# Weight staging pool reopened with a different depth before the last Mamba item, and the transposes of the scan output moved into the following chunk

A Trainium2 kernel in Tile, reviewed for correctness before it was run.

## The reference

~~~python
import jax, jax.numpy as jnp
from jax import lax
import numpy as np
D_MODEL = 1024
BATCH = 1
SEQ = 2048
DEPTH = 2
N_A_LAYERS = DEPTH // 2
N_B_LAYERS = DEPTH - N_A_LAYERS
SSM_EXPAND = 2
D_INNER = SSM_EXPAND * D_MODEL
SSM_HEAD_DIM = 64
SSM_HEADS = D_INNER // SSM_HEAD_DIM
SSM_GROUPS = 4
SSM_STATE = 128
CONV_WIDTH = 4
CHUNK = 256
CONV_DIM = D_INNER + 2 * SSM_GROUPS * SSM_STATE
SSM_IN_DIM = D_INNER + CONV_DIM + SSM_HEADS
MLA_HEADS = 16
QK_NOPE = 64
QK_ROPE = 32
V_HEAD = 64
Q_LORA = 384
KV_LORA = 256
ROPE_BASE = 10000.0
Q_BLOCK = 128
MLA_IN_DIM = Q_LORA + MLA_HEADS * V_HEAD
EPS = 1e-6
kernel_name = "yoco_mamba2_mla_hybrid"
def rms_norm(x, g):
    xf = x.astype(jnp.float32)
    y = xf * lax.rsqrt(jnp.mean(xf * xf, axis=-1, keepdims=True) + EPS)
    return (y * g.astype(jnp.float32)).astype(x.dtype)
def rope_tables(positions):
    inv = ROPE_BASE ** (-jnp.arange(0, QK_ROPE, 2, dtype=jnp.float32) / QK_ROPE)
    ang = positions.astype(jnp.float32)[..., None] * inv
    return jnp.cos(ang), jnp.sin(ang)
def apply_rope(x, cos, sin):
    x1, x2 = jnp.split(x.astype(jnp.float32), 2, axis=-1)
    out = jnp.concatenate([x1 * cos - x2 * sin, x1 * sin + x2 * cos], axis=-1)
    return out.astype(x.dtype)
def causal_depthwise_conv(u, w, b):
    K = w.shape[0]
    S = u.shape[1]
    up = jnp.pad(u, ((0, 0), (K - 1, 0), (0, 0)))
    out = b
    for k in range(K):
        out = out + up[:, k:k + S, :] * w[k]
    return out
def ssd_chunked_scan(xh, dt, A, Bm, Cm):
    Bsz, S, H, P = xh.shape
    G, N = Bm.shape[2], Bm.shape[3]
    Hg = H // G
    nc = -(-S // CHUNK)
    pad = nc * CHUNK - S
    def chunkify(t):
        t = jnp.pad(t, [(0, 0), (0, pad)] + [(0, 0)] * (t.ndim - 2))
        t = t.reshape((Bsz, nc, CHUNK) + t.shape[2:])
        return jnp.moveaxis(t, 1, 0)
    xc = chunkify(xh.reshape(Bsz, S, G, Hg, P))
    dtc = chunkify(dt.reshape(Bsz, S, G, Hg))
    Bc = chunkify(Bm)
    Cc = chunkify(Cm)
    A_g = A.reshape(G, Hg)
    causal = jnp.tril(jnp.ones((CHUNK, CHUNK), dtype=bool))[None, :, :, None, None]
    def step(state, inp):
        x_c, dt_c, B_c, C_c = inp
        cum = jnp.cumsum(dt_c * A_g, axis=1)
        seg = cum[:, :, None] - cum[:, None, :]
        L = jnp.exp(jnp.where(causal, seg, -jnp.inf))
        CB = jnp.einsum('btgn,bsgn->btsg', C_c, B_c)
        y_intra = jnp.einsum('btsg,btsgh,bsgh,bsghp->btghp', CB, L, dt_c, x_c)
        y_inter = jnp.einsum('btgn,bghpn,btgh->btghp', C_c, state, jnp.exp(cum))
        w_end = jnp.exp(cum[:, -1:] - cum) * dt_c
        new_state = state * jnp.exp(cum[:, -1])[..., None, None] + \
            jnp.einsum('bsgn,bsgh,bsghp->bghpn', B_c, w_end, x_c)
        return new_state, y_intra + y_inter
    state0 = jnp.zeros((Bsz, G, Hg, P, N), jnp.float32)
    _, yc = lax.scan(step, state0, (xc, dtc, Bc, Cc))
    return jnp.moveaxis(yc, 0, 1).reshape(Bsz, nc * CHUNK, H, P)[:, :S]
def mamba2_mixer(h, w_in, conv_w, conv_b, dt_bias, A_log, D_skip, g_out, w_out):
    Bsz, S, _ = h.shape
    proj = h @ w_in
    z, xBC, dt_raw = jnp.split(proj, [D_INNER, D_INNER + CONV_DIM], axis=-1)
    xBC = jax.nn.silu(causal_depthwise_conv(xBC, conv_w, conv_b))
    xs, Bm, Cm = jnp.split(xBC, [D_INNER, D_INNER + SSM_GROUPS * SSM_STATE], axis=-1)
    dt = jax.nn.softplus((dt_raw + dt_bias).astype(jnp.float32))
    A = -jnp.exp(A_log.astype(jnp.float32))
    xh = xs.reshape(Bsz, S, SSM_HEADS, SSM_HEAD_DIM).astype(jnp.float32)
    y = ssd_chunked_scan(
        xh, dt, A,
        Bm.reshape(Bsz, S, SSM_GROUPS, SSM_STATE).astype(jnp.float32),
        Cm.reshape(Bsz, S, SSM_GROUPS, SSM_STATE).astype(jnp.float32))
    y = y + D_skip.astype(jnp.float32)[:, None] * xh
    y = y.reshape(Bsz, S, D_INNER) * jax.nn.silu(z.astype(jnp.float32))
    y = y.reshape(Bsz, S, SSM_GROUPS, D_INNER // SSM_GROUPS)
    y = y * lax.rsqrt(jnp.mean(y * y, axis=-1, keepdims=True) + EPS)
    y = y.reshape(Bsz, S, D_INNER) * g_out.astype(jnp.float32)
    return y.astype(h.dtype) @ w_out
def mla_shared_kv(h, g_kv_in, w_dkv, g_ckv, w_ukv, cos, sin):
    Bsz, S, _ = h.shape
    hn = rms_norm(h, g_kv_in)
    ckv, k_rope = jnp.split(hn @ w_dkv, [KV_LORA], axis=-1)
    ckv = rms_norm(ckv, g_ckv)
    kv = (ckv @ w_ukv).reshape(Bsz, S, MLA_HEADS, QK_NOPE + V_HEAD)
    k_nope, v = jnp.split(kv, [QK_NOPE], axis=-1)
    k_rope = apply_rope(k_rope, cos, sin)
    return k_nope, k_rope, v
def causal_block_attention(q_nope, q_rope, k_nope, k_rope, v):
    S = q_nope.shape[1]
    scale = (QK_NOPE + QK_ROPE) ** -0.5
    local = jnp.arange(Q_BLOCK)
    outs = []
    for i in range(S // Q_BLOCK):
        q0 = i * Q_BLOCK
        kv_len = q0 + Q_BLOCK
        s = jnp.einsum('bqhd,bkhd->bhqk', q_nope[:, q0:kv_len], k_nope[:, :kv_len]) + \
            jnp.einsum('bqhr,bkr->bhqk', q_rope[:, q0:kv_len], k_rope[:, :kv_len])
        s = s.astype(jnp.float32) * scale
        mask = (q0 + local)[:, None] >= jnp.arange(kv_len)[None, :]
        p = jax.nn.softmax(jnp.where(mask, s, -jnp.inf), axis=-1).astype(v.dtype)
        outs.append(jnp.einsum('bhqk,bkhd->bqhd', p, v[:, :kv_len]))
    return jnp.concatenate(outs, axis=1)
def mla_mixer(h, k_nope, k_rope, v, cos, sin, w_in, g_q, w_uq, w_out):
    Bsz, S, _ = h.shape
    cq, gate = jnp.split(h @ w_in, [Q_LORA], axis=-1)
    q = (rms_norm(cq, g_q) @ w_uq).reshape(Bsz, S, MLA_HEADS, QK_NOPE + QK_ROPE)
    q_nope, q_rope = jnp.split(q, [QK_NOPE], axis=-1)
    q_rope = apply_rope(q_rope, cos[:, :, None, :], sin[:, :, None, :])
    o = causal_block_attention(q_nope, q_rope, k_nope, k_rope, v)
    o = o.reshape(Bsz, S, MLA_HEADS * V_HEAD) * jax.nn.silu(gate)
    return o @ w_out
def setup_inputs(seed: int = 0) -> dict:
    key = jax.random.key(seed)
    ks = jax.random.split(key, 24)
    f32 = jnp.float32
    def nrm(k, shape, fan_in):
        return jax.random.normal(k, shape, f32) * (fan_in ** -0.5)
    def gain(k, shape):
        return 1.0 + 0.01 * jax.random.normal(k, shape, f32)
    x = jax.random.normal(ks[0], (BATCH, SEQ, D_MODEL), f32)
    offset = jax.random.randint(ks[1], (BATCH, 1), 0, 4096, dtype=jnp.int32)
    positions = offset + jnp.arange(SEQ, dtype=jnp.int32)[None, :]
    g_pre = gain(ks[2], (DEPTH, D_MODEL))
    ssm_w_in = nrm(ks[3], (N_A_LAYERS, D_MODEL, SSM_IN_DIM), D_MODEL)
    ssm_conv_w = nrm(ks[4], (N_A_LAYERS, CONV_WIDTH, CONV_DIM), CONV_WIDTH)
    ssm_conv_b = 0.01 * jax.random.normal(ks[5], (N_A_LAYERS, CONV_DIM), f32)
    dt0 = jnp.exp(jax.random.uniform(ks[6], (N_A_LAYERS, SSM_HEADS), f32,
                                     np.log(1e-3), np.log(1e-1)))
    ssm_dt_bias = dt0 + jnp.log(-jnp.expm1(-dt0))
    ssm_A_log = jnp.log(jax.random.uniform(ks[7], (N_A_LAYERS, SSM_HEADS), f32, 1.0, 16.0))
    ssm_D = 1.0 + 0.1 * jax.random.normal(ks[8], (N_A_LAYERS, SSM_HEADS), f32)
    ssm_g_out = gain(ks[9], (N_A_LAYERS, D_INNER))
    ssm_w_out = nrm(ks[10], (N_A_LAYERS, D_INNER, D_MODEL), D_INNER)
    kv_g_in = gain(ks[11], (D_MODEL,))
    kv_w_down = nrm(ks[12], (D_MODEL, KV_LORA + QK_ROPE), D_MODEL)
    kv_g_latent = gain(ks[13], (KV_LORA,))
    kv_w_up = nrm(ks[14], (KV_LORA, MLA_HEADS * (QK_NOPE + V_HEAD)), KV_LORA)
    mla_w_in = nrm(ks[15], (N_B_LAYERS, D_MODEL, MLA_IN_DIM), D_MODEL)
    mla_g_q = gain(ks[16], (N_B_LAYERS, Q_LORA))
    mla_w_uq = nrm(ks[17], (N_B_LAYERS, Q_LORA, MLA_HEADS * (QK_NOPE + QK_ROPE)), Q_LORA)
    mla_w_out = nrm(ks[18], (N_B_LAYERS, MLA_HEADS * V_HEAD, D_MODEL), MLA_HEADS * V_HEAD)
    g_final = gain(ks[19], (D_MODEL,))
    return {
        'x': x, 'positions': positions, 'g_pre': g_pre,
        'ssm_w_in': ssm_w_in, 'ssm_conv_w': ssm_conv_w, 'ssm_conv_b': ssm_conv_b,
        'ssm_dt_bias': ssm_dt_bias, 'ssm_A_log': ssm_A_log, 'ssm_D': ssm_D,
        'ssm_g_out': ssm_g_out, 'ssm_w_out': ssm_w_out,
        'kv_g_in': kv_g_in, 'kv_w_down': kv_w_down, 'kv_g_latent': kv_g_latent, 'kv_w_up': kv_w_up,
        'mla_w_in': mla_w_in, 'mla_g_q': mla_g_q, 'mla_w_uq': mla_w_uq, 'mla_w_out': mla_w_out,
        'g_final': g_final,
    }
def reference(x, positions, g_pre, ssm_w_in, ssm_conv_w, ssm_conv_b, ssm_dt_bias, ssm_A_log,
              ssm_D, ssm_g_out, ssm_w_out, kv_g_in, kv_w_down, kv_g_latent, kv_w_up,
              mla_w_in, mla_g_q, mla_w_uq, mla_w_out, g_final):
    cos, sin = rope_tables(positions)
    h = x
    shared_kv = None
    for l in range(DEPTH):
        hn = rms_norm(h, g_pre[l])
        if l < N_A_LAYERS:
            h = h + mamba2_mixer(hn, ssm_w_in[l], ssm_conv_w[l], ssm_conv_b[l], ssm_dt_bias[l],
                                 ssm_A_log[l], ssm_D[l], ssm_g_out[l], ssm_w_out[l])
        else:
            if shared_kv is None:
                shared_kv = mla_shared_kv(h, kv_g_in, kv_w_down, kv_g_latent, kv_w_up, cos, sin)
            k_nope, k_rope, v = shared_kv
            j = l - N_A_LAYERS
            h = h + mla_mixer(hn, k_nope, k_rope, v, cos, sin,
                              mla_w_in[j], mla_g_q[j], mla_w_uq[j], mla_w_out[j])
    return rms_norm(h, g_final)
_drawn_inputs = setup_inputs
def setup_inputs(seed=0):
    import zlib
    import numpy as np
    out = dict(_drawn_inputs(seed))
    spreads = {}
    factors = {'g_pre': 5.167,
     'ssm_conv_b': 5.359,
     'ssm_g_out': 8.0,
     'kv_g_in': 8.0,
     'kv_g_latent': 8.0,
     'mla_g_q': 8.0,
     'g_final': 181.584,
     'ssm_D': 26.908}
    for name, (base, spread) in spreads.items():
        noise = np.random.default_rng([zlib.crc32(name.encode()), seed]).standard_normal(out[name].shape)
        drawn = base * np.exp(spread * noise) if base else spread * noise
        out[name] = __import__('jax').numpy.asarray(drawn.astype(out[name].dtype))
    for name, factor in factors.items():
        out[name] = (out[name] * factor).astype(out[name].dtype)
    return out
~~~

## The kernel before

This version passed the check below.

Parts that the change does not touch are left out, as marked.

~~~python
from contextlib import ExitStack
from itertools import zip_longest
import numpy as np
import concourse.bass as bass
import concourse.tile as tile
from concourse import mybir
from concourse._compat import with_exitstack
F32 = mybir.dt.float32
F32R = mybir.dt.float32r
BF16 = mybir.dt.bfloat16
F16 = mybir.dt.float16
I32 = mybir.dt.int32
AF = mybir.ActivationFunctionType
ALU = mybir.AluOpType
AX = mybir.AxisListType
PSUM = bass.MemoryType.PSUM
DRAM = bass.MemoryType.DRAM
P = 128
T = 2048
D = 1024
DI = 2048
G = 4
H = 32
NH = 16
EPS = 1e-6
TB = 512
NB = T // TB
KD = D // P
NEG = -1.0e30
WRAW = 3
WSP = 6
AHEAD = 10
UPS = (0, 1, 2, 3, 6, 4, 5)
NP = 24
SZ = 4
EV0 = ['big', 'Xp', 'big', 'Sp', 'wsp']
EV1 = ['big', 'yT', 'Xp', 'big', 'Sp']
LAG = 20
DEPTH = 2
CREDIT = (
# ... lines 41 to 45 left out
MAGIC = 12582912.0
PSCALE = 32768.0
TINY = 2.0 ** -100
TWO_PI = 6.283185307179586
PI_LO = 3.1415925
INV = [
# ... lines 52 to 56 left out
PACKED = (("ident", P), ("triu", P), ("mask", P), ("g0", KD), ("go", 16), ("cw", 96), ("cb", 24),
          ("g1", KD), ("gk", KD), ("gkl", 2), ("gqs", 3), ("inv", 1),
          ("dtb", H), ("ea", H), ("Dsk", H))
PACK = sum(n for _, n in PACKED)
C1, C2, C3 = 6.28125, 1.93500518798828125e-3, 3.01991598196e-7
class Net:
    def __init__(self, tc, a):
        self.tc, self.nc, self.a = tc, tc.nc, a
        self.n = 0
        self.raws, self.turn = ["y", "Xd"], False
    def name(self, s):
        self.n += 1
        return f"{s}_{self.n}"
    def t(self, pool, tag, shape, dt=F32, bufs=None):
        return pool.tile(shape, dt, name=self.name(tag), tag=tag, bufs=bufs)
    def mm3(self, out, l_hi, l_lo, r_hi, r_lo, start, stop):
        mm = self.nc.tensor.matmul
        mm(out, l_hi, r_hi, start=start, stop=False)
        mm(out, l_hi, r_lo, start=False, stop=False)
        mm(out, l_lo, r_hi, start=False, stop=stop)
    def sweep(self, nk, banks, weights, product, evacuate):
        ni, w = len(banks), {}
        order = [(k, i) for i in range(ni) for k in (0, 1)]
        order += [(k, i) for k in range(2, nk - 2) for i in range(ni)]
        order += [(k, i) for i in range(ni) for k in (nk - 2, nk - 1)]
        for n, (k, i) in enumerate(order):
# ... lines 83 to 87 left out
            if n % ni == ni - 1:
                yield
    def split(self, hi, lo, src, scale=None):
        nc = self.nc
        if scale is None:
            nc.scalar.activation(hi, src, AF.Copy)
            nc.vector.tensor_tensor(lo, src, hi.bitcast(F32), ALU.subtract)
        else:
            nc.scalar.activation(hi, src, AF.Copy, scale=scale)
            nc.vector.scalar_tensor_tensor(lo, src, scale, hi.bitcast(F32), ALU.mult, ALU.subtract)
    def pair16(self, hi, lo, src, scale=1.0):
        self.nc.scalar.activation(hi, src, AF.Copy, scale=scale)
        self.nc.vector.scalar_tensor_tensor(lo, src, scale, hi, ALU.mult, ALU.subtract)
    def raw(self, late):
        if not late:
            return self.t(self.wp, "wraw", [P, TB], bufs=WRAW)
        self.raws = self.raws[::-1]
        return self.t(self.sp, self.raws[0], [P, TB], bufs=2)
    def wunit(self, src, n, scale=None, late=False):
        with self.tc.high_priority(AHEAD):
            raw = self.raw(late)
            self.nc.sync.dma_start(raw[:, :n], src)
            if late:
                self.turn = not self.turn
                w = [self.t(self.sp, f"st{2 * self.turn + i}", [P, TB], F32R, bufs=1) for i in range(2)]
            else:
                u = self.t(self.wp, "wsp", [P, 2, TB], F32R, bufs=WSP)
                w = [u[:, i, :] for i in range(2)]
            self.split(w[0][:, :n], w[1][:, :n], raw[:, :n], scale)
        return w
    def powers(self, ss, n, up, down):
        v = self.nc.vector
        ps = self.t(self.pp, "tr", [P, TB], bufs=4)
        self.nc.tensor.matmul(ps[:, :n], self.ones, ss, start=True, stop=True)
        x = self.t(self.sm, "pwx", [P, 4])[:, :n]
        v.tensor_scalar(x, ps[:, :n], 1e-30, None, ALU.max)
# ... lines 124 to 131 left out
    def w_in(self, kind, g, k):
# ... lines 133 to 136 left out
        return w[:, c0:c0 + 512]
    def scan(self, g, kinds, place, hold=False):
        nc = self.nc
        ss = self.t(self.sm, "ss", [P, 3, 4], bufs=2)
        for kind in kinds:
            per = 4 if kind == 0 else 2
            for i in range(KD // per):
                x = place(kind)
                n = D // per
# ... lines 146 to 164 left out
    def settle(self):
        for d, u in self.owed:
            self.nc.sync.dma_start(d, u)
        self.owed = []
    def wpair(self, b, kind, g, k, w):
        if k in w:
            return w.pop(k)
        nc, n = self.nc, 256 if kind == 0 else 512
        with self.tc.high_priority(AHEAD):
            u = self.t(self.wp, "wsp", [P, 2, 2, n], F16, bufs=WSP)
            d = self.wi_d[kind][g, k // 2]
            if b == 0:
                raws = []
                for j in range(2):
                    raw = self.held.pop((kind, g, k + j), None)
                    if raw is None:
                        raw = self.t(self.wp, "wraw", [P, TB], bufs=WRAW)[:, :n]
                        nc.sync.dma_start(raw.rearrange("p (n c) -> p n c", n=2) if kind == 0 else raw,
                                          self.w_in(kind, g, k + j))
                    raws.append(raw)
                self.settle()
                for j, raw in enumerate(raws):
                    self.pair16(u[:, j, 0], u[:, j, 1], raw, self.up[:, g, kind:kind + 1])
                self.owed.append((d, u))
            else:
                self.settle()
# ... lines 191 to 210 left out
    def rows_rms(self, tiles, junk, width):
        nc = self.nc
        ms = self.t(self.sm, "ms", [P, 4])
        for i, (x, j) in enumerate(zip(tiles, junk)):
            nc.scalar.activation(j, x, AF.Square, scale=float(width) ** -0.5,
                                 accum_out=ms[:, i:i + 1])
        return self.rsqrt(self.sm, ms[:, :len(tiles)], len(tiles))
    def transposed(self, tiles, k, tag="tr"):
        ps = self.t(self.pp, tag, [P, TB], bufs=4)
        for i, x in enumerate(tiles):
            self.nc.tensor.transpose(ps[:, i * P:(i + 1) * P], x[:, k * P:(k + 1) * P], self.ident)
        return ps
    def constants(self, cp):
        nc, a = self.nc, self.a
        self.pack = cp.tile([P, PACK], F32, name="pack")
        self.idb = cp.tile([P, P], BF16, name="idb")
        self.mk = cp.tile([P, 2 * P], BF16, name="mk")
        at = 0
        for name, n in PACKED:
            setattr(self, name, self.pack[:, at:at + n])
            at += n
    def layer_constants(self, cp):
        nc, a = self.nc, self.a
        nc.sync.dma_start(self.pack, a["c_pack"])
        wdt = self.t(self.wp, "wraw", [P, TB], bufs=WRAW)[:, :KD * H]
        nc.sync.dma_start(wdt.rearrange("p (k c) -> p k c", k=KD),
                          a["ssm_w_in"][:, DI + 3072:].rearrange("(k p) c -> p k c", p=P))
        self.ones_r = cp.tile([P, P], F32R, name="ones")
        self.ones = self.ones_r.bitcast(F32)
        nc.vector.memset(self.ones, 1.0)
        self.halo = cp.tile([P, 24, 3], F32, name="halo")
        nc.vector.memset(self.halo, 0.0)
        self.halfpi = cp.tile([P, 1], F32, name="halfpi")
        nc.vector.memset(self.halfpi, TWO_PI / 4)
        nc.vector.memset(self.mk[:, P:], NEG)
        self.wdt = cp.tile([P, KD, 2, H], F16, name="wdt")
        self.up, self.down = (cp.tile([P, G, 3], F32, name=n) for n in ("up", "down"))
        self.half = cp.tile([P, G], F32, name="half")
        self.xdown = cp.tile([P, 1], F32, name="xdown")
        self.wss, self.gou = (cp.tile([P, n], F32, name=m) for m, n in (("wss", 32), ("gou", 16)))
        self.wod = cp.tile([P, 1], F32, name="wod")
        self.dtdown = cp.tile([P, 1], F32, name="dtdown")
        ss = self.t(self.sm, "ss", [P, 3, 4], bufs=2)[:, 0, :2]
        junk = self.t(self.sp, "yt", [P, D], BF16, bufs=2)
        nc.scalar.activation(junk[:, :KD], self.g0, AF.Square, accum_out=ss[:, 0:1])
        nc.scalar.activation(junk[:, :KD * H], wdt, AF.Square, accum_out=ss[:, 1:2])
        up, down = (self.t(self.sm, n, [P, 2], bufs=1) for n in ("up0", "down0"))
        self.powers(ss, 2, up, down)
        nc.vector.tensor_scalar(self.xdown, down[:, 0:1], 32.0, None, ALU.mult)
        nc.vector.tensor_scalar(self.dtdown, down[:, 1:2], self.xdown, None, ALU.mult)
        nc.vector.tensor_scalar(self.g0, self.g0, up[:, 0:1], 1.0 / 32, ALU.mult, ALU.mult)
        self.pair16(self.wdt[:, :, 0], self.wdt[:, :, 1], wdt.rearrange("p (k c) -> p k c", k=KD), up[:, 1:2])
        nc.vector.tensor_scalar(self.cw, self.cw, 0.5, None, ALU.mult)
        nc.vector.tensor_scalar(self.cb, self.cb, 0.5, None, ALU.mult)
        nc.vector.tensor_scalar(self.gqs, self.gqs, 96.0 ** -0.5, None, ALU.mult)
        nc.scalar.activation(self.ea, self.ea, AF.Exp)
        nc.vector.tensor_copy(self.idb, self.ident)
        nc.vector.tensor_copy(self.mk[:, 0:P], self.mask)
    def layers(self):
        with ExitStack() as ctx:
            tc = self.tc
            early = ExitStack()
            self.hh = early.enter_context(tc.tile_pool(name="hh", bufs=8, side="right"))
            self.wp = ctx.enter_context(tc.tile_pool(name="wp", bufs=4))
            self.sp = ctx.enter_context(tc.tile_pool(name="sp", bufs=2))
            cp = ctx.enter_context(tc.tile_pool(name="fc", bufs=1))
            self.fd = ctx.enter_context(tc.tile_pool(name="fd", bufs=2, space=DRAM))
            self.mamba(cp)
            self.mla(early)
    def mamba(self, cp):
        nc = self.nc
        self.state = [None] * G
        self.xn, self.xT, self.dtv, self.conv, self.sz, self.yT, self.rr, self.hs = {}, {}, {}, {}, {}, {}, {}, {}
        items = [(b, g) for b in range(NB) for g in range(G)]
        self.load_x(0, self.a["x"][0:TB])
        self.layer_constants(cp)
        self.held, self.owed = {}, []
        first = [self.t(self.sp, "big", [P, D], bufs=2) for _ in range(2)]
        first += [self.t(self.hh, "hs", [P, D], bufs=4) for _ in range(4)]
        first += [self.t(self.sp, "yT", [P, D], bufs=4) for _ in range(4)]
        def later(kind):
            return self.t(self.hh, "hx", [P, D], bufs=4)
        def together(*parts):
            for group in zip_longest(*parts):
                yield
        hold = self.scan(0, (0,), lambda kind: first.pop(0), True)
        rest = [self.scan(0, (kind,), lambda kind: first.pop(0), True) for kind in (1, 2)]
        ahead = self.scan(1, (0, 1, 2), later)
        for part in (hold, self.prep(0, self.g0), rest[0], self.steps(0), together(self.xbc(0, 0), rest[1]),
                     together(self.zgate(0, 0), ahead)):
            for _ in part:
                pass
        for n, (b, g) in enumerate(items):
            parts, total = [], 0
            if n:
                parts.append(self.outp(*items[n - 1]))
                total += 8
            if n + 1 < len(items):
                parts += [self.xbc(*items[n + 1]), self.zgate(*items[n + 1])]
                total += 24
            else:
                parts.append(self.mla_gate(0, 0))
                total += 8
            if b == 0 and g < 2:
                parts.append(self.scan(g + 2, (0, 1, 2), later))
                total += 11
            if g == G - 2 and b + 1 < NB:
# ... lines 318 to 329 left out
                        next(scan, None)
                        done += 1
            for _ in scan:
                pass
        self.tail = self.outp(*items[-1])
    def value_scale(self):
        nc, v = self.nc, self.nc.vector
        for n in range(2):
            cs = slice(1024 + n * 512, 1536 + n * 512)
            raw = [self.t(self.wp, "wraw", [P, TB], bufs=WRAW) for _ in range(2)]
            u = self.t(self.wp, "wsp", [P, 2, TB], F32R, bufs=WSP)
            for k in range(2):
                nc.sync.dma_start(raw[k], self.a["kv_w_up"][k * P:(k + 1) * P, cs])
                nc.scalar.activation(u[:, k], raw[k], AF.Abs, scale=self.gkl[:, k:k + 1])
            yield
            ps = self.t(self.pp, "tr", [P, TB], bufs=4)
            for k in range(2):
                nc.tensor.matmul(ps, self.ones_r, u[:, k], start=k == 0, stop=k == 1)
            x = self.t(self.sp, "cacc", [P, TB], bufs=2)
            v.tensor_scalar(x, ps, TINY, None, ALU.max)
# ... lines 350 to 361 left out
    def load_x(self, b, src, tag="hx"):
# ... lines 363 to 368 left out
        for c in range(parts):
            for i, x in enumerate(xs):
# ... lines 371 to 373 left out
                else:
                    nc.vector.tensor_scalar(v, v, r[:, i:i + 1], None, ALU.mult)
    def prep(self, b, gain=None, tag="tr", each=4):
        xs = self.xn.pop(b)
        self.xT[b] = []
        for k in range(KD):
            ps = self.transposed(xs, k, tag)
            if gain is None:
                u = self.t(self.xq, "xT", [P, 2, TB], F32R, bufs=8)
                self.split(u[:, 0, :], u[:, 1, :], ps)
            else:
                u = self.t(self.xq, "xT", [P, 2, TB], F16, bufs=8)
                self.pair16(u[:, 0, :], u[:, 1, :], ps, gain[:, k:k + 1])
            self.xT[b].append(u)
            if k % each == each - 1:
                yield
    def xbc(self, b, g):
        nc, xT = self.nc, self.xT[b]
        outs = []
        for kind, chans, tag, bufs in ((0, [16 + g, 20 + g], "BC", 4), (1, [4 * g + j for j in range(4)], "xs", 8)):
            banks, made = [self.t(self.pp, "mm", [P, TB], bufs=4) for _ in chans], {}
            def weights(k):
                return self.wpair(b, kind, g, k, made)
# ... lines 397 to 399 left out
            def evacuate(bank, i):
# ... lines 401 to 412 left out
                nc.vector.scalar_tensor_tensor(o, o, 1.0, acc, ALU.add, ALU.mult)
                outs.append(o)
            yield from self.sweep(KD, banks, weights, product, evacuate)
        self.conv[b, g] = outs
    def zgate(self, b, g):
        nc, xT = self.nc, self.xT[b]
        banks, out, made = [self.t(self.pp, "mm", [P, TB], bufs=4) for _ in range(4)], [], {}
        def weights(k):
            return self.wpair(b, 2, g, k, made)
# ... lines 422 to 424 left out
        def evacuate(bank, i):
            sz = self.t(self.sp, "sz", [P, TB], bufs=SZ)
            nc.scalar.activation(sz, bank, AF.Tanh, scale=self.half[:, g:g + 1])
            nc.vector.scalar_tensor_tensor(sz, sz, 1.0, bank, ALU.add, ALU.mult)
            out.append(sz)
        yield from self.sweep(KD, banks, weights, product, evacuate)
        self.sz[b, g] = out
    def w_out(self, b, g, n, j, made):
        if j in made:
            return made.pop(j)
        nc = self.nc
        def load(raw, j):
            r0 = g * 512 + j * P
            nc.sync.dma_start(raw, self.a["ssm_w_out"][r0:r0 + P, n * 512:(n + 1) * 512])
        def gain(x, j):
            return x[:, 4 * g + j:4 * g + j + 1]
        with self.tc.high_priority(AHEAD):
            if b == 0:
                raw, u = self.raw(False), self.t(self.wp, "wsp", [P, 2, TB], F32R, bufs=WSP)
                load(raw, j)
                self.settle()
                self.split(u[:, 0], u[:, 1], raw, gain(self.go, j))
                at = 8 * g + 4 * n + j
                nc.scalar.activation(self.t(self.sp, "yt", [P, D], BF16, bufs=2)[:, :TB], raw, AF.Square,
                                     scale=gain(self.go, j), accum_out=self.wss[:, at:at + 1])
                return u[:, 0], u[:, 1]
            u, d = self.t(self.wp, "wsp", [P, 2, 2, TB], F16, bufs=WSP), self.wo_d[g, n, j // 2]
            if b == 1:
                raws = [self.raw(False) for _ in range(2)]
                for i in range(2):
                    load(raws[i], j + i)
                self.settle()
                for i in range(2):
                    self.pair16(u[:, i, 0], u[:, i, 1], raws[i], gain(self.gou, j + i))
                self.owed.append((d, u))
            else:
                self.settle()
# ... lines 462 to 472 left out
    def outp(self, b, g):
        nc, a, t0 = self.nc, self.a, b * TB
        if g == 0:
            self.hs[b] = [self.t(self.hh, "hs", [P, D], bufs=4) for _ in range(4)]
            for i in range(4):
                nc.sync.dma_start(self.hs[b][i], a["x"][t0 + i * P:t0 + (i + 1) * P, :])
        hs, yT, rr = self.hs[b], self.yT.pop((b, g)), self.rr.pop((b, g))
        for n in range(2):
            banks = [self.t(self.pp, "mm", [P, TB], bufs=4) for _ in range(4)]
            made = {}
            def weights(j):
                return self.w_out(b, g, n, j, made)
            def product(bank, j, i, w, start, stop):
                self.mm3(bank, yT[i][:, 0, j, :], yT[i][:, 1, j, :], *w, start, stop)
            def evacuate(bank, i):
                hv = hs[i][:, n * 512:(n + 1) * 512]
# ... lines 489 to 495 left out
    def steps(self, b):
        nc, v, xT = self.nc, self.nc.vector, self.xT[b]
        ps = self.t(self.pp, "tr", [P, TB], bufs=4)
        for k in range(KD):
            for n in range(2):
                nc.tensor.matmul(ps[0:2 * H, :], self.wdt[:, k].rearrange("p n h -> p (n h)"), xT[k][:, n, :],
                                 start=k + n == 0, stop=k + n == KD)
        wk = self.t(self.sp, "big", [P, D], bufs=2)
        rt = self.t(self.sp, "yt", [2 * H, TB], bufs=2)
        nc.scalar.activation(rt, ps[0:2 * H, :], AF.Copy, scale=self.dtdown[0:2 * H])
        ps = self.t(self.pp, "tr", [P, TB], bufs=4)
        for c in range(4):
            nc.tensor.transpose(ps[:, c * 2 * H:(c + 1) * 2 * H], rt[:, c * P:(c + 1) * P],
                                self.ident[0:2 * H, 0:2 * H])
        both = ps[:, 0:8 * H].rearrange("p (c n h) -> p c n h", c=4, n=2)
        raw, e, q, p, dA, cT = (wk[:, n * P:n * P + P] for n in range(6))
# ... lines 512 to 529 left out
        v.tensor_tensor(p, p, e, ALU.mult)
        dt = tmp("d_dt")
        v.scalar_tensor_tensor(dt, raw, 0.0, p, ALU.max, ALU.add)
        v.tensor_tensor(v4(dA), v4(dt), b4(self.ea), ALU.mult)
        ps = self.t(self.pp, "tr", [P, TB], bufs=4)
        nc.tensor.matmul(ps[:, 0:P], self.triu, dA, start=True, stop=True)
        nc.tensor.matmul(ps[:, P:2 * P], self.ones, dA, start=True, stop=True)
        nc.tensor.matmul(ps[:, 2 * P:3 * P], dA, self.triu, start=True, stop=True)
        cum, ecum, dec, wend = tmp("d_cum"), tmp("d_ecum"), tmp("d_dec"), tmp("d_wend")
        nc.scalar.activation(cum, ps[:, 0:P], AF.Copy)
# ... lines 540 to 542 left out
        nc.scalar.activation(wend, wend, AF.Exp, scale=-1.0)
        v.tensor_tensor(wend, wend, dt, ALU.mult)
        v.tensor_copy(cT, ps[:, 2 * P:3 * P])
        d = self.fd.tile([P, P], F32, name=self.name("cumT"), tag="cumT")
        nc.sync.dma_start(d, cT)
        self.dtv[b] = dt, cum, ecum, dec, wend, d
        yield
    def ssd(self, b, g):
        nc, v, act = self.nc, self.nc.vector, self.nc.scalar.activation
        dt, cum, ecum, dec, wend, cumT = self.dtv[b]
        BT, CT, *xs = self.conv.pop((b, g))
        szs = self.sz.pop((b, g))
        ms = self.t(self.sm, "ms", [P, 4])
        pw = self.t(self.sm, "pw", [P, 4])
        self.yT[b, g] = []
        def v8(x):
            return x.rearrange("p (h d) -> p h d", h=8)
        def pair(tag, n, bufs):
            return self.t(self.sp, tag, [P, 2, n], F32R, bufs=bufs)
        def halves(u, x):
            act(u[:, 0], x, AF.Copy)
            nc.gpsimd.tensor_tensor(u[:, 1], x, u[:, 0].bitcast(F32), ALU.subtract)
            return u
        if b:
            old = halves(pair("Sp", TB, 1), self.state[g])
        for c in range(4):
            s = slice(c * P, (c + 1) * P)
            h0 = c * H + g * 8
            def heads(x):
                return x[:, h0:h0 + 8].unsqueeze(2).to_broadcast([P, 8, 64])
            first = b == 0 and c == 0
            last = b == NB - 1 and c == 3
            E = self.t(self.sp, "big", [P, D], bufs=2).rearrange("p (h t) -> p h t", h=8)
            nc.sync.dma_start(E.rearrange("p h t -> p (h t)"),
                              cumT[h0:h0 + 8, :].rearrange("h t -> (h t)").partition_broadcast(P))
            pb = self.t(self.pp, "tr", [P, TB], bufs=4)
            nc.tensor.transpose(pb[:, 0:P], BT[:, s], self.ident)
            nc.tensor.matmul(pb[:, P:2 * P], BT[:, s], CT[:, s], start=True, stop=True)
            Bt = pair("Bt", P, 2)
            self.split(Bt[:, 0], Bt[:, 1], pb[:, 0:P])
            if not first:
                Ct = halves(pair("Ct", P, 2), CT[:, s])
            CB = self.t(self.sp, "CB", [P, P], bufs=2)
            v.tensor_tensor(CB, pb[:, P:2 * P], self.triu, ALU.mult)
            for h in range(8):
                v.tensor_scalar(E[:, h, :], E[:, h, :], cum[:, h0 + h:h0 + h + 1], 0.0, ALU.subtract, ALU.max)
            act(E, E, AF.Exp, scale=-1.0)
            v.tensor_tensor(E, E, CB.unsqueeze(1).to_broadcast([P, 8, P]), ALU.mult)
            yield
            px = self.t(self.pp, "tr", [P, TB], bufs=4)
            for j in range(4):
                nc.tensor.transpose(px[:, j * P:(j + 1) * P], xs[j][:, s], self.ident)
            Xd, Xw = self.t(self.sp, "Xd", [P, TB], bufs=2), self.t(self.sp, "Xw", [P, TB], bufs=1)
            with self.tc.high_priority(20):
                v.tensor_tensor(v8(Xd), v8(px), heads(dt), ALU.mult)
            y = self.t(self.sp, "y", [P, TB], bufs=2)
            for h in range(8):
                hc = slice(h * 64, (h + 1) * 64)
# ... lines 601 to 603 left out
            Xp = halves(pair("Xp", TB, 1), Xw)
            yi = self.t(self.pp, "tr", [P, TB], bufs=4)
            for h in range(8):
                hc = slice(h * 64, (h + 1) * 64)
                for t in (slice(0, 64), slice(64, P)):
                    nc.tensor.matmul(yi[t, hc], E[:, h, t], Xd[:, hc], start=True, stop=True)
            v.tensor_tensor(y, y, yi, ALU.add)
            if not first:
                pi = self.t(self.pp, "tr", [P, TB], bufs=4)
                self.mm3(pi, Ct[:, 0], Ct[:, 1], old[:, 0], old[:, 1], True, True)
                t = self.t(self.sp, "yt", [P, TB], bufs=2)
# ... lines 615 to 617 left out
            if not last:
                pst = self.t(self.pp, "tr", [P, TB], bufs=4)
                self.mm3(pst, Bt[:, 0], Bt[:, 1], Xp[:, 0], Xp[:, 1], True, True)
                if first:
# ... lines 622 to 624 left out
                    st = self.state[g]
                    v.tensor_tensor(v8(st), v8(st), heads(dec), ALU.mult)
                    v.tensor_tensor(st, st, pst, ALU.add)
                if c < 3:
                    old = halves(pair("Sp", TB, 1), st)
            yield
            v.scalar_tensor_tensor(y, y, self.down[:, g, 2:3], szs[c], ALU.mult, ALU.mult)
            junk = self.t(self.sp, "yt", [P, TB], bufs=2)
            act(junk, y, AF.Square, scale=0.5 * 512.0 ** -0.5, accum_out=ms[:, c:c + 1])
            ps = self.t(self.pp, "tr", [P, TB], bufs=4)
            if b:
                e = self.t(self.sm, "pwe", [P, 1], I32)
                v.tensor_scalar(e, ms[:, c:c + 1].bitcast(I32), 24, None, ALU.logical_shift_right)
                v.tensor_scalar(e, e, -1, 127 + 63 + 8, ALU.mult, ALU.add)
                v.tensor_scalar(pw[:, c:c + 1].bitcast(I32), e, 23, None, ALU.logical_shift_left)
                act(y, y, AF.Copy, scale=pw[:, c:c + 1])
            for j in range(4):
                nc.tensor.transpose(ps[:, j * P:(j + 1) * P], y[:, j * P:(j + 1) * P], self.ident)
            u = self.t(self.sp, "yT", [P, 2, 4, P], F16 if b else F32R, bufs=4)
            (self.pair16 if b else self.split)(u[:, 0], u[:, 1], ps.rearrange("p (j t) -> p j t", j=4))
            self.yT[b, g].append(u)
            yield
        r = self.rsqrt(self.sm, ms, 4)
        rr = self.t(self.sm, "rr", [P, 4])
        if b:
            v.tensor_scalar(pw.bitcast(I32), pw.bitcast(I32), -1, 0x7F000000, ALU.mult, ALU.add)
            v.scalar_tensor_tensor(rr, r, self.wod, pw, ALU.mult, ALU.mult)
        else:
            v.tensor_scalar(rr, r, 0.5, None, ALU.mult)
        self.rr[b, g] = rr
    def ev(self, dt=F32R):
        self.evs = self.evs[1:] + self.evs[:1]
        tag = self.evs[0]
        if tag == "wsp":
            return self.t(self.wp, tag, [P, 2, TB], dt, bufs=WSP)
        bufs = {"big": 2, "yT": 4}.get(tag, 1)
        return self.t(self.sp, tag, [P, 2, TB], dt, bufs=bufs)
    def mla(self, early):
        def go(part, n=99):
            for _ in range(n):
                if next(part, self) is self:
                    break
        for b in range(NB):
            last = b == NB - 1
# ... lines 669 to 699 left out
            go(after)
            self.xT.pop(NB + b)
            if b == NB - 2:
                early.close()
                self.open_heads()
    def rope_tables(self, b):
# ... lines 706 to 722 left out
    def rope(self, p1, p2, cos, sin, d1, d2, n, t0):
        nc, v = self.nc, self.nc.vector
        for pa, fa, pb, fb, op, d in ((p1, cos, p2, sin, ALU.subtract, d1), (p1, sin, p2, cos, ALU.add, d2)):
# ... lines 726 to 730 left out
            u = self.ev()
            self.split(u[:n, 0, :], u[:n, 1, :], x[:n])
            nc.gpsimd.dma_start(d[:, :, t0:t0 + TB], u[:n].bitcast(F32))
    def token_gemm(self, xT, w, width, tag):
        banks = [self.t(self.pp, tag, [P, TB], bufs=4) for _ in range(4)]
        for k in range(KD):
            u = w(k)
            for i in range(4):
                s = slice(i * P, (i + 1) * P)
                self.mm3(banks[i][:, :width], xT[k][:, 0, s], xT[k][:, 1, s],
                         u[0][:, :width], u[1][:, :width], k == 0, k == KD - 1)
        return banks
    def latent(self, banks, width, total):
# ... lines 744 to 751 left out
        return nrm, raw
    def turned(self, nrm, gain, place):
        out = []
        for k in range(nrm[0].shape[1] // P):
            ps = self.transposed(nrm, k)
            u = place()
            self.split(u[0], u[1], ps, gain[:, k:k + 1])
            out.append(u)
        return out
    def mla_kv_down(self, b, tables):
# ... lines 762 to 766 left out
        yield
        self.cT = self.turned(nrm, self.gkl,
                              lambda: [self.t(self.sp, "BC", [P, TB], F32R, bufs=4) for _ in range(2)])
        pk = []
        for j in range(2):
            ps = self.t(self.pp, "tr", [P, TB], bufs=4)
            for i in range(4):
                nc.tensor.transpose(ps[0:16, i * P:(i + 1) * P], raw[i][:, 256 + 16 * j:272 + 16 * j], self.ident)
            pk.append(ps)
        self.rope(pk[0], pk[1], *tables, self.kr_d[0:16], self.kr_d[16:32], 16, b * TB)
    def mla_cq(self, b):
        w_in = self.a["mla_w_in"]
        banks = self.token_gemm(
            self.xT[NB + b],
            lambda k: self.wunit(w_in[k * P:(k + 1) * P, 0:384], 384, self.g1[:, k:k + 1]), 384, "tr")
        nrm, _ = self.latent(banks, 384, 384)
        yield
        def place():
            u = self.t(self.sp, "yT", [P, 2, TB], F32R, bufs=4)
            return u[:, 0, :], u[:, 1, :]
        self.qT += self.turned(nrm, self.gqs, place)
    def mla_gate(self, b, n):
        nc, v, xT, t0, c0 = self.nc, self.nc.vector, self.xT[NB + b], b * TB, 384 + n * 512
        banks = [self.t(self.pp, "mm" if n == 0 else "tr", [P, TB], bufs=4) for _ in range(4)]
        def weights(k):
            return self.wunit(self.a["mla_w_in"][k * P:(k + 1) * P, c0:c0 + 512], 512, self.g1[:, k:k + 1], b + n > 0)
# ... lines 793 to 795 left out
        def evacuate(bank, i):
# ... lines 797 to 800 left out
            (nc.sync if b == NB - 1 else nc.gpsimd).dma_start(self.gate_d[r0:r0 + P, t0:t0 + TB], sz)
        yield from self.sweep(KD, banks, weights, product, evacuate)
    def mla_up(self, b, tables):
        nc, a, cT, t0 = self.nc, self.a, self.cT, b * TB
        def bank(tag):
            return self.t(self.pp, tag, [P, TB], bufs=4)
        def chan(xT, u, i, tag):
            ps, s = bank(tag), slice(i * P, (i + 1) * P)
            for k, x in enumerate(xT):
                self.mm3(ps, u[k][0][:, s], u[k][1][:, s], x[0], x[1], k == 0, k == len(xT) - 1)
            return ps
        def out(ps, d):
            u = self.ev()
            self.split(u[:, 0, :], u[:, 1, :], ps)
            nc.gpsimd.dma_start(d[:, :, t0:t0 + TB], u.bitcast(F32))
        def groups():
# ... lines 817 to 847 left out
    def open_heads(self):
        self.tail = ExitStack()
        self.hp = self.tail.enter_context(
            self.tc.tile_pool(name="hp", bufs=2, side="right", reuse_waits="tile"))
# ... lines 852 to 865 left out
    def load_v(self, h):
        V = self.vals[h] = self.t(self.xq, "xT", [P, T // P, P], F16, bufs=8)
        self.nc.gpsimd.dma_start(V, self.v_d[:, h * P:(h + 1) * P].rearrange("(k p) d -> p k d", p=P))
    def load_q(self, h, n):
        nc, ts = self.nc, slice(n * TB, (n + 1) * TB)
        Q = self.quer[h, n] = self.t(self.xq, "xT", [96, 2, TB], F32R, bufs=8)
# ... lines 872 to 878 left out
    def attention(self):
        with ExitStack() as ctx:
            self.wo = self.tail.enter_context(self.tc.tile_pool(name="wo", bufs=1, side="right", reuse_waits="tile"))
            self.wraw = []
            sp = ctx.enter_context(self.tc.tile_pool(name="asp", bufs=2, reuse_waits="tile"))
            with self.tc.manual_schedule(engines={mybir.EngineType.PE}):
                self.heads(sp)
    def heads(self, sp):
# ... lines 887 to 898 left out
        def scores(h, qb, st):
# ... lines 900 to 904 left out
            Q, K = quer.pop((h, qb)), keys[h]
# ... lines 906 to 941 left out
            for f in late:
                f()
        def turn(h, qb, kb, st):
            jj = max(kb - 4 * qb, 0)
            pt = self.t(self.pp, "tr", [P, TB], bufs=4)
# ... lines 947 to 1004 left out
    def back(self):
        nc, a, v, hp = self.nc, self.a, self.nc.vector, self.hp
        with ExitStack() as ctx:
            sp = ctx.enter_context(self.tc.tile_pool(name="bsp", bufs=2, reuse_waits="tile"))
# ... lines 1009 to 1011 left out
            W = []
# ... lines 1013 to 1063 left out
            for k in range(KD):
# ... lines 1065 to 1069 left out
                if k == 2:
                    gf = sp.tile([P, D], F32, name="gf")
# ... lines 1072 to 1109 left out
    def run(self):
        tc = self.tc
        with ExitStack() as whole:
            cp = whole.enter_context(tc.tile_pool(name="const", bufs=1))
            dp = whole.enter_context(tc.tile_pool(name="dram", bufs=1, space=DRAM))
            self.pp = whole.enter_context(tc.tile_pool(name="pp", bufs=4, space=PSUM))
            self.sm = whole.enter_context(tc.tile_pool(name="sm", bufs=4))
            self.constants(cp)
            self.h_d = dp.tile([T, D], F32, name="h_d")
            self.gate_d = dp.tile([D, T], F32, name="gate_d")
            self.o_d = dp.tile([D, T], F32, name="o_d")
            self.ri_d = dp.tile([NH, T], F32, name="ri_d")
            self.qn_d = dp.tile([1024, 2, T], F32, name="qn_d")
            self.q1_d = dp.tile([256, 2, T], F32, name="q1_d")
            self.q2_d = dp.tile([256, 2, T], F32, name="q2_d")
            self.kn_d = dp.tile([1024, 2, T], F32, name="kn_d")
            self.kr_d = dp.tile([32, 2, T], F32, name="kr_d")
            self.v_d = dp.tile([T, 2048], F16, name="v_d")
            self.wv_d = dp.tile([256, 1024], F32, name="wv_d")
            self.us_d = dp.tile([1024], F32, name="us_d")
            self.wi_d = [dp.tile([G, KD // 2, P, 2, 2, n], F16, name=f"wi{i}_d") for i, n in enumerate((256, 512, 512))]
            self.wo_d = dp.tile([G, 2, 2, P, 2, 2, TB], F16, name="wo_d")
            self.xq = whole.enter_context(tc.tile_pool(name="xq", bufs=8, side="right"))
# ... lines 1133 to 1136 left out
def layout(x, positions, g_pre, ssm_w_in, ssm_conv_w, ssm_conv_b, ssm_dt_bias, ssm_A_log, ssm_D,
# ... lines 1138 to 1144 left out
    pack = {
# ... lines 1146 to 1148 left out
        "inv": np.tile(np.array(INV, np.float32), P // 16)[:, None],
# ... lines 1150 to 1152 left out
        "dtb": np.tile(np.asarray(ssm_dt_bias), (P, 1)), "ea": np.tile(np.asarray(ssm_A_log), (P, 1)),
        "Dsk": np.tile(np.asarray(ssm_D), (P, 1)),
# ... lines 1155 to 1167 left out
def kernel(**inputs):
# ... lines 1169 to 1173 left out
    for k, v in arrays.items():
        aps[k] = nc.dram_tensor(f"in_{k}_dram", v.shape, mybir.dt.from_np(v.dtype), kind="ExternalInput").ap()
    aps["out"] = nc.dram_tensor("out_0_dram", (T, D), F32, kind="ExternalOutput").ap()
# ... lines 1177 to 1181 left out
~~~

## The change

During the Mamba layer the kernel streams many raw weight tiles, so the weight pool now holds six raw slots and four split slots. Before the last item it is closed and reopened as three raw and six split slots for the MLA phase, with tile-level reuse waits. In `ssd`, the four PE transposes of each chunk's `y` are held back until the next chunk's `E` work has been issued, so TensorE need not wait on the gate, square and scaling chain that finishes `y`. The total SBUF footprint and the arithmetic stay the same.

~~~diff
--- before.py
+++ after.py
@@ -26,10 +26,9 @@
 TB = 512
 NB = T // TB
 KD = D // P
 NEG = -1.0e30
-WRAW = 3
-WSP = 6
+DEEP = ((6, 4), (3, 6))
 AHEAD = 10
 UPS = (0, 1, 2, 3, 6, 4, 5)
 NP = 24
 SZ = 4
@@ -99,9 +98,9 @@
         self.nc.scalar.activation(hi, src, AF.Copy, scale=scale)
         self.nc.vector.scalar_tensor_tensor(lo, src, scale, hi, ALU.mult, ALU.subtract)
     def raw(self, late):
         if not late:
-            return self.t(self.wp, "wraw", [P, TB], bufs=WRAW)
+            return self.t(self.wp, "wraw", [P, TB], bufs=self.depth[0])
         self.raws = self.raws[::-1]
         return self.t(self.sp, self.raws[0], [P, TB], bufs=2)
     def wunit(self, src, n, scale=None, late=False):
         with self.tc.high_priority(AHEAD):
@@ -110,9 +109,9 @@
             if late:
                 self.turn = not self.turn
                 w = [self.t(self.sp, f"st{2 * self.turn + i}", [P, TB], F32R, bufs=1) for i in range(2)]
             else:
-                u = self.t(self.wp, "wsp", [P, 2, TB], F32R, bufs=WSP)
+                u = self.t(self.wp, "wsp", [P, 2, TB], F32R, bufs=self.depth[1])
                 w = [u[:, i, :] for i in range(2)]
             self.split(w[0][:, :n], w[1][:, :n], raw[:, :n], scale)
         return w
     def powers(self, ss, n, up, down):
@@ -170,16 +169,16 @@
         if k in w:
             return w.pop(k)
         nc, n = self.nc, 256 if kind == 0 else 512
         with self.tc.high_priority(AHEAD):
-            u = self.t(self.wp, "wsp", [P, 2, 2, n], F16, bufs=WSP)
+            u = self.t(self.wp, "wsp", [P, 2, 2, n], F16, bufs=self.depth[1])
             d = self.wi_d[kind][g, k // 2]
             if b == 0:
                 raws = []
                 for j in range(2):
                     raw = self.held.pop((kind, g, k + j), None)
                     if raw is None:
-                        raw = self.t(self.wp, "wraw", [P, TB], bufs=WRAW)[:, :n]
+                        raw = self.t(self.wp, "wraw", [P, TB], bufs=self.depth[0])[:, :n]
                         nc.sync.dma_start(raw.rearrange("p (n c) -> p n c", n=2) if kind == 0 else raw,
                                           self.w_in(kind, g, k + j))
                     raws.append(raw)
                 self.settle()
@@ -231,9 +230,9 @@
             at += n
     def layer_constants(self, cp):
         nc, a = self.nc, self.a
         nc.sync.dma_start(self.pack, a["c_pack"])
-        wdt = self.t(self.wp, "wraw", [P, TB], bufs=WRAW)[:, :KD * H]
+        wdt = self.t(self.wp, "wraw", [P, TB], bufs=self.depth[0])[:, :KD * H]
         nc.sync.dma_start(wdt.rearrange("p (k c) -> p k c", k=KD),
                           a["ssm_w_in"][:, DI + 3072:].rearrange("(k p) c -> p k c", p=P))
         self.ones_r = cp.tile([P, P], F32R, name="ones")
         self.ones = self.ones_r.bitcast(F32)
@@ -270,12 +269,13 @@
         with ExitStack() as ctx:
             tc = self.tc
             early = ExitStack()
             self.hh = early.enter_context(tc.tile_pool(name="hh", bufs=8, side="right"))
-            self.wp = ctx.enter_context(tc.tile_pool(name="wp", bufs=4))
             self.sp = ctx.enter_context(tc.tile_pool(name="sp", bufs=2))
             cp = ctx.enter_context(tc.tile_pool(name="fc", bufs=1))
             self.fd = ctx.enter_context(tc.tile_pool(name="fd", bufs=2, space=DRAM))
+            self.room, self.depth = ctx.enter_context(ExitStack()), DEEP[0]
+            self.wp = self.room.enter_context(tc.tile_pool(name="wp", bufs=4))
             self.mamba(cp)
             self.mla(early)
     def mamba(self, cp):
         nc = self.nc
@@ -301,8 +301,12 @@
             for _ in part:
                 pass
         for n, (b, g) in enumerate(items):
             parts, total = [], 0
+            if n + 1 == len(items):
+                self.room.close()
+                self.wp = self.room.enter_context(self.tc.tile_pool(name="wq", bufs=4, reuse_waits="tile"))
+                self.depth = DEEP[1]
             if n:
                 parts.append(self.outp(*items[n - 1]))
                 total += 8
             if n + 1 < len(items):
@@ -335,10 +339,10 @@
     def value_scale(self):
         nc, v = self.nc, self.nc.vector
         for n in range(2):
             cs = slice(1024 + n * 512, 1536 + n * 512)
-            raw = [self.t(self.wp, "wraw", [P, TB], bufs=WRAW) for _ in range(2)]
-            u = self.t(self.wp, "wsp", [P, 2, TB], F32R, bufs=WSP)
+            raw = [self.t(self.wp, "wraw", [P, TB], bufs=self.depth[0]) for _ in range(2)]
+            u = self.t(self.wp, "wsp", [P, 2, TB], F32R, bufs=self.depth[1])
             for k in range(2):
                 nc.sync.dma_start(raw[k], self.a["kv_w_up"][k * P:(k + 1) * P, cs])
                 nc.scalar.activation(u[:, k], raw[k], AF.Abs, scale=self.gkl[:, k:k + 1])
             yield
@@ -439,17 +443,17 @@
         def gain(x, j):
             return x[:, 4 * g + j:4 * g + j + 1]
         with self.tc.high_priority(AHEAD):
             if b == 0:
-                raw, u = self.raw(False), self.t(self.wp, "wsp", [P, 2, TB], F32R, bufs=WSP)
+                raw, u = self.raw(False), self.t(self.wp, "wsp", [P, 2, TB], F32R, bufs=self.depth[1])
                 load(raw, j)
                 self.settle()
                 self.split(u[:, 0], u[:, 1], raw, gain(self.go, j))
                 at = 8 * g + 4 * n + j
                 nc.scalar.activation(self.t(self.sp, "yt", [P, D], BF16, bufs=2)[:, :TB], raw, AF.Square,
                                      scale=gain(self.go, j), accum_out=self.wss[:, at:at + 1])
                 return u[:, 0], u[:, 1]
-            u, d = self.t(self.wp, "wsp", [P, 2, 2, TB], F16, bufs=WSP), self.wo_d[g, n, j // 2]
+            u, d = self.t(self.wp, "wsp", [P, 2, 2, TB], F16, bufs=self.depth[1]), self.wo_d[g, n, j // 2]
             if b == 1:
                 raws = [self.raw(False) for _ in range(2)]
                 for i in range(2):
                     load(raws[i], j + i)
@@ -562,8 +566,16 @@
         def halves(u, x):
             act(u[:, 0], x, AF.Copy)
             nc.gpsimd.tensor_tensor(u[:, 1], x, u[:, 0].bitcast(F32), ALU.subtract)
             return u
+        turn = []
+        def turned():
+            y, ps = turn.pop(), self.t(self.pp, "tr", [P, TB], bufs=4)
+            for j in range(4):
+                nc.tensor.transpose(ps[:, j * P:(j + 1) * P], y[:, j * P:(j + 1) * P], self.ident)
+            u = self.t(self.sp, "yT", [P, 2, 4, P], F16 if b else F32R, bufs=4)
+            (self.pair16 if b else self.split)(u[:, 0], u[:, 1], ps.rearrange("p (j t) -> p j t", j=4))
+            self.yT[b, g].append(u)
         if b:
             old = halves(pair("Sp", TB, 1), self.state[g])
         for c in range(4):
             s = slice(c * P, (c + 1) * P)
@@ -587,8 +599,10 @@
             for h in range(8):
                 v.tensor_scalar(E[:, h, :], E[:, h, :], cum[:, h0 + h:h0 + h + 1], 0.0, ALU.subtract, ALU.max)
             act(E, E, AF.Exp, scale=-1.0)
             v.tensor_tensor(E, E, CB.unsqueeze(1).to_broadcast([P, 8, P]), ALU.mult)
+            if turn:
+                turned()
             yield
             px = self.t(self.pp, "tr", [P, TB], bufs=4)
             for j in range(4):
                 nc.tensor.transpose(px[:, j * P:(j + 1) * P], xs[j][:, s], self.ident)
@@ -630,21 +644,17 @@
             yield
             v.scalar_tensor_tensor(y, y, self.down[:, g, 2:3], szs[c], ALU.mult, ALU.mult)
             junk = self.t(self.sp, "yt", [P, TB], bufs=2)
             act(junk, y, AF.Square, scale=0.5 * 512.0 ** -0.5, accum_out=ms[:, c:c + 1])
-            ps = self.t(self.pp, "tr", [P, TB], bufs=4)
             if b:
                 e = self.t(self.sm, "pwe", [P, 1], I32)
                 v.tensor_scalar(e, ms[:, c:c + 1].bitcast(I32), 24, None, ALU.logical_shift_right)
                 v.tensor_scalar(e, e, -1, 127 + 63 + 8, ALU.mult, ALU.add)
                 v.tensor_scalar(pw[:, c:c + 1].bitcast(I32), e, 23, None, ALU.logical_shift_left)
                 act(y, y, AF.Copy, scale=pw[:, c:c + 1])
-            for j in range(4):
-                nc.tensor.transpose(ps[:, j * P:(j + 1) * P], y[:, j * P:(j + 1) * P], self.ident)
-            u = self.t(self.sp, "yT", [P, 2, 4, P], F16 if b else F32R, bufs=4)
-            (self.pair16 if b else self.split)(u[:, 0], u[:, 1], ps.rearrange("p (j t) -> p j t", j=4))
-            self.yT[b, g].append(u)
+            turn.append(y)
             yield
+        turned()
         r = self.rsqrt(self.sm, ms, 4)
         rr = self.t(self.sm, "rr", [P, 4])
         if b:
             v.tensor_scalar(pw.bitcast(I32), pw.bitcast(I32), -1, 0x7F000000, ALU.mult, ALU.add)
@@ -655,9 +665,9 @@
     def ev(self, dt=F32R):
         self.evs = self.evs[1:] + self.evs[:1]
         tag = self.evs[0]
         if tag == "wsp":
-            return self.t(self.wp, tag, [P, 2, TB], dt, bufs=WSP)
+            return self.t(self.wp, tag, [P, 2, TB], dt, bufs=self.depth[1])
         bufs = {"big": 2, "yT": 4}.get(tag, 1)
         return self.t(self.sp, tag, [P, 2, TB], dt, bufs=bufs)
     def mla(self, early):
         def go(part, n=99):
~~~

## The check

The check is the build for the chip, then a run in the instruction-level simulator with its race detector on. The run must end, and the outputs must be finite and agree with the reference within bounds. The ways it can end:

A. it passes
B. a data race: two accesses to the same memory (SBUF, PSUM or DRAM) that nothing orders, a PSUM bank conflict among them
C. a semaphore race: a wait that different increments can meet, or an increment or clear that is not ordered with a wait and can change what the wait sees
D. deadlock or hang: instructions wait on each other for ever, whether the build finds the cycle, the simulator stops, or the run times out
E. NaN or inf turns up in an output or on the way
F. wrong values: finite, but they differ from the reference by more than the check allows
G. a read of memory that was never written or still holds another tile's data, or an access out of bounds
H. the build refuses the kernel: no space, an operand or instruction that the hardware rules do not allow, or a check of the builder such as low-precision accumulation
I. the chip stops the program with an error

## The review, before the run

**SBUF space and pool nesting.** A `wraw` slot is 2 KiB per partition and a `wsp` slot is 4 KiB. The old pool took 3·2 + 6·4 = 30 KiB. `DEEP[0]` takes 6·2 + 4·4 = 28 KiB and `DEEP[1]` takes 30 KiB again, so the peak is unchanged.

The pool is now opened after `sp`, `fc` and the DRAM pool `fd`, so it is the last left-side SBUF pool when `self.room.close()` runs. `hh` and `xq` are on the right. Closing an `ExitStack` and entering it again is legal, and `ctx` unwinds `room` first. `hp`, `wo`, `asp` and `bsp` already use `reuse_waits="tile"`.

**Tiles that could outlive the close.** `self.owed` holds `wsp` tiles that still need a store. Entries are added only by `wpair` at b==0 and `w_out` at b==1. The other branches shown call `self.settle()`, so the list is empty long before item 15.

`self.held` takes its tiles from `first`, which is made in `sp` and `hh`. The `made` dictionaries belong to sweeps that end within their item. `xbc` and `zgate` of the last item run at n = 14 and leave their results in `sp`. `outp(14)`, `mla_gate(0, 0)` and the tail `outp` read `self.wp` and `self.depth` when they run, so they get `wq`.

**Overlap of old and new slots.** A 4 KiB `wq` slot may cover two old `wraw` slots. Every access to the old tiles is traced before the close, and none depends on a `wq` tile. The reuse waits therefore point backwards and cannot form a cycle. The extra 2 KiB at the top was inside the old footprint and is written before it is read.

**Four `wsp` slots instead of six during Mamba.** In `wpair` one tile holds two values of k. The live set is the current tile, the owed tile and the next one. At b==0 `w_out` uses one tile per j; the sweep with nk=4 holds j=0,1 and then j=2,3, so two are live.

The owed tile's store is traced before the first write of the next tile. `value_scale` holds one tile across a yield. The counts stay within four, and the six raw slots only add room. After the switch both depths equal the former constants.

**Deferred transposes.** `turn` holds at most one `y`. It is appended at the end of chunk c and popped in chunk c+1 before the new `y` is allocated; `y` has two slots. The call after the loop handles chunk 3, so `self.yT[b, g]` still receives four tiles in order.

For b>0, `act(y, y, AF.Copy, scale=pw[:, c:c + 1])` comes before the append, so the transposes see the scaled value. `pw` is inverted in place only after the final `turned()`. The number of yields is still five per chunk. The final `turned()` and the assignment of `rr` share the same last segment, which already had to finish before `outp` popped `rr`.

**PSUM and `yT` slots.** The `tr` order becomes pb(c+1), ps(c), px(c+1). The readers of `pb` are traced before ps(c). While ps(c) waits for a `yT` slot, the previous `outp` releases that slot using only `mm` banks, so it needs nothing from `tr`. The `tr` tags remain one bank each, with four `tr` and four `mm`. Tile still orders PE writes against ACT and DVE reads.

**Names and numerics.** The local `turn` and `turned` do not clash with `self.turn` or `self.turned`. Dtypes, scales and shapes are unchanged. `WRAW` and `WSP` are gone; every visible use is replaced, and a leftover in an omitted line would stop the build.

**Least trusted place.** This is the mid-kernel pool swap with its differently shaped slots, together with the drop to four `wsp` slots. The lines shown close both.

Chances: A 84%, B 2%, C 1%, D 5%, E 1%, F 1%, G 2%, H 4%, I 0%.

Forecast: A

## The result

The version passed the check. It also gave the right result on a Trainium2 chip.

## Why

The version passed the check and gave the right result on a Trainium2 chip, and the version before passed the check too. Both changes move storage or order and leave the arithmetic alone.

**Closing the weight pool.** As for its tiles, a pool can be closed safely if no later line touches them. In the lines shown, the list that carries `wsp` tiles from one sweep to the next is `self.owed`. It grows in `wpair` at b==0 and in `w_out` at b==1. The last such `w_out` belongs to item (1, 3), and its `outp` is appended at n = 8. From n = 9 on, `w_out` runs with b of 2 or more and takes the branch that calls `self.settle()` without appending. The close happens at n = 15, so the list is empty by then. Doing the swap while a pair was still owed would have left a store reading a tile of a closed pool (not run).

The weights used at n = 15 come from `outp(14)` and `mla_gate(0, 0)`. Both are created below the swap and read `self.wp` and `self.depth` when they execute. The convolution and gate outputs for that item were made at n = 14; the gate outputs lie in `sp`, and the lines that allocate the convolution outputs are left out.

**Reusing the bytes.** The new slots do not line up with the old ones: six slots of 2 KiB and four of 4 KiB become three and six. The `wq` pool asks for tile-level reuse waits with `reuse_waits="tile"`, and the same kernel already uses that for `hp`, `wo`, `asp` and `bsp`. If all old accesses precede the close in code order, the waits of new tiles on old ones point backwards and add no cycle by themselves; the build found none.

Opening the pool after `sp`, `fc` and `fd` makes it the last one opened among those on that side. Had it stayed first and been closed there, the close would have been out of nesting order (not run).

**Space.** The first phase needs 28 KiB per partition and the second 30 KiB. The version before held 30 KiB throughout, so the later pool asks for no more than had already fitted.

**Four split slots in the first phase.** `sweep` with four k values visits k = 0, 1 over all i and then k = 2, 3, so `w_out` at b==0 keeps two tiles live. `wpair` packs two k values into one tile and settles the owed store before the first write of the next. That leaves room under four. The build, which finds slot deadlocks, went through.

**The delayed transposes.** `turn.append(y)` comes at the end of a chunk. `if turn: turned()` comes in the next chunk, before that chunk's `y` is created. So one old `y` is pending against two slots. For b > 0 the line `act(y, y, AF.Copy, scale=pw[:, c:c + 1])` is traced before the append, so the transpose reads scaled data.

The call after the loop supplies the fourth tile. Without it `self.yT[b, g]` would have three entries, and `yT[i]` in `outp` would fail at i = 3 while the kernel is being built (not run).

**PSUM.** The `tr` tag still has four slots of one bank each. The order is now `pb` of chunk c+1, `ps` of chunk c, then `px`. From the second item on, if `yT` has no free slot, the reader that must release one is the previous item's `outp`, which in the lines shown needs `mm` banks and weights and no `tr` bank, so the wait can end.

**Not settled.** Most of the lines that step and drain the generators of each item are left out, so the emptiness of the old pool at n = 15 is partly an inference. No run shown tried another swap point or a plain reuse mode. Nothing shown tells whether the change made the kernel faster.

## On a chip

A simulator pass leaves open what depends on the chip's own state and timing: the Trainium skill's page "PSUM — Partial Sum Buffer" says that PSUM data and written-bits persist from the kernel that ran before, and that a bank collision lets the program run to its end with an error status. Here the chip result is reported as right, but how many runs that was and under what load is not shown.

## The review in hindsight

The forecast was right. Two steps decided it: following `self.owed` to the point where only the branches that settle remain, and finding that the `turn` list never holds more than one `y` against two slots.

There are small flaws. "Every access to the old tiles is traced before the close" is stated as a fact, yet it needs each item's generators to be drained before the next trip, and the lines that would show it for `parts` are left out; it was an inference.

The count of live `wsp` tiles took `outp`, `xbc` and `zgate` one at a time and did not ask whether they run side by side. The `mm` tag has four slots, and `outp` and `zgate` each take all four, so the two cannot both hold all their banks at once; this alone does not bound the live `wsp` tiles.

The remark that `pw` is inverted after the final `turned()` carries no weight, since `turned()` never reads `pw`; the scaling line in the loop is what matters.

## What to carry to other kernels

When a pool is closed and reopened in mid-kernel, list every container that can carry its tiles across the close, such as deferred stores, prefetched weights and half-run generators, and show for each by trip count that it is empty. Then compare the bytes of both layouts with what fitted before. When work is deferred by one trip, check that the old tile has a slot until its late reader, that in-place updates come before the hand-over, and that the last trip's work is flushed after the loop.
